# A change to a kernel

A Trainium2 kernel in raw Bass. Each change is traced through the code before it is run; then its result is given, and at the end why.

## The inputs

From the reference program:

~~~python
D_MODEL = 1024
BATCH = 1
SEQ = 512
DEPTH = 1
DEC_BATCH = 8
DEC_SEQ = 1
PAST_LEN = 2048
PAGE_SIZE = 128
D_MIX = 2 * D_MODEL
D_ATTN = D_MIX // 2
D_SSM = D_MIX - D_ATTN
MLA_HEADS = 8
QK_NOPE = 128
QK_ROPE = 64
V_HEAD = D_ATTN // MLA_HEADS
Q_RANK = 384
KV_RANK = 256
ROPE_THETA = 10000.0
SOFTMAX_SCALE = (QK_NOPE + QK_ROPE) ** -0.5
SSD_HEADDIM = 64
SSD_HEADS = D_SSM // SSD_HEADDIM
SSD_GROUPS = 2
HEADS_PER_GROUP = SSD_HEADS // SSD_GROUPS
D_STATE = 128
CONV_W = 4
CONV_DIM = D_SSM + 2 * SSD_GROUPS * D_STATE
CHUNK = 128
Q_BLOCK = 128
EPS = 1e-6
NEG_BIG = -1e30
SPLIT_POINTS = (Q_RANK,
                Q_RANK + KV_RANK,
                Q_RANK + KV_RANK + QK_ROPE,
                Q_RANK + KV_RANK + QK_ROPE + D_ATTN,
                Q_RANK + KV_RANK + QK_ROPE + D_ATTN + D_SSM,
                Q_RANK + KV_RANK + QK_ROPE + D_ATTN + D_SSM + CONV_DIM)
D_IN_PROJ = SPLIT_POINTS[-1] + SSD_HEADS
kernel_name = 'hymba_mla_ssd_decode_step'
~~~

The reference program's inputs, by name, type and shape:

~~~text
x_prompt: float32 [1, 512, 1024]
x_sample: float32 [8, 1, 1024]
cache_ckv: float32 [1, 160, 128, 256]
cache_krope: float32 [1, 160, 128, 64]
state_conv: float32 [1, 8, 3, 1536]
state_ssm: float32 [1, 8, 16, 64, 128]
page_table: int32 [8, 16]
norm_pre: float32 [1, 1024]
w_in: float32 [1, 1024, 4304]
q_a_norm: float32 [1, 384]
w_q_b: float32 [1, 384, 1536]
kv_a_norm: float32 [1, 256]
w_uk: float32 [1, 256, 8, 128]
w_uv: float32 [1, 256, 8, 128]
conv_w: float32 [1, 4, 1536]
conv_b: float32 [1, 1536]
dt_bias: float32 [1, 16]
a_log: float32 [1, 16]
d_skip: float32 [1, 16]
ssm_norm: float32 [1, 1024]
w_out: float32 [1, 2048, 1024]
norm_post: float32 [1, 1024]
~~~

## The kernel

This version passes the check below. Parts that the changes do not touch are left out, as marked.

~~~python
import concourse.bass as bass
from concourse import mybir
from contextlib import ExitStack
F = mybir.dt.float32
R = mybir.dt.float32r
I32 = mybir.dt.int32
ALU = mybir.AluOpType
ACT = mybir.ActivationFunctionType
AX = mybir.AxisListType
P = 128
D = 1024
NT, NB = 512, 8
TT = NT + NB
HALF = TT // 2
KD = D // P
H, NOPE, ROPE, VH = 8, 128, 64, 128
QR, KVR = 384, 256
SH, HD, GR, NS = 16, 64, 2, 128
CH, NCH = 128, 4
XT = 12
PAST, PAGE = 2048, 128
NPAGE = PAST // PAGE
PHYS = 160
SCALE = (NOPE + ROPE) ** -0.5
EPS = 1e-6
NEG = -1e30
TILES = ([("qa", k) for k in range(3)] + [("c", k) for k in range(2)] + [("kd", 0)]
         + [("z", k) for k in range(4)] + [("x", k) for k in range(XT)] + [("z", k) for k in range(4, 16)])
ITEMS = ([("in", j) for j in range(10)] + [("qb", j) for j in range(6)] + [("in", j) for j in range(10, 34)]
         + [("out", h, m, k, 1 - k if h == 0 else k) for h in range(2) for m in range(8) for k in range(2)])
NIN = 40
UNIT0, _u = [], 0
for _it in ITEMS:
    UNIT0.append(_u)
    _u += {"in": 2, "qb": 4, "out": _it[3] if _it[0] == "out" else 0}[_it[0]]
UNIT0.append(_u)
NIN_UNITS = UNIT0[NIN]
NSTEP = 2 * NPAGE
SLOT = [divmod(16 * 19 + 3 + 32 * n // 3, 16) for n in range(NSTEP)]
VSLOT = [divmod(min(16 * 19 + 32 * (n + 1) // 3 + 10, 16 * NIN - 1), 16) for n in range(NSTEP - 1)]
C_PRE, C_QA, C_KV, C_CW, C_CB, C_D, C_SN, C_PN = 0, 8, 11, 13, 61, 73, 81, 89
NCOL = 97
M_ID, M_ONE, M_TRI, M_MQ, M_ML = range(5)
T_E0, T_E1, T_RQ, T_RK = range(4)
NORM_TILES = [8, 3, 2, 4, 4, 16]
NORM_WIDTH = [D, QR, KVR, 512, 512, D]
SQ0 = [sum(NORM_TILES[:i]) for i in range(7)]
SUMS = [3, 2, 1, 0, 0, 12]
SUM0 = [sum(SUMS[:i]) for i in range(7)]
INV0 = [0, 2, 4, 6, 6, 6]
SHARE = 5
NOUT = 16
TOT0 = [0, 2, 4, 6, 6, 7]
RING = [("k", 0), ("k", 1)]
for _h in range(H):
    RING += [("t", _h, 0), ("t", _h, 1)] + ([("k", _h + 2)] if _h + 2 < H else []) + [("t", _h, 2), ("t", _h, 3)]
RING_AT = {use: n for n, use in enumerate(RING)}
FIRST_NEEDS = {(NIN, 0): 13, (NIN, 6): 14, (NIN, 7): 15, (NIN + 1, 7): 16}
GROUP_SCALE = {4: (0, 1), 5: (2, 3), 6: (4, 5), 7: (6, 7)}
SSM_HIGH = {5: (0, 1), 6: (2, 3), 7: (4, 5), 8: (6, 7)}
SSM_LOW = {5: (0,), 6: (1, 2), 7: (3, 4), 8: (5, 6, 7)}
GROUP_AT = {3: 0, 5: 1}
NDEC = 6
QUADS = {-1: (0, 1), 0: (2, 3), 1: (4,), 2: (5,), 3: (6,), 4: (7, 8), 5: (9, 10), 6: (11, 12), 7: (13, 14)}
STORES = {0: 0, 1: 1, 3: 2, 4: 3, 5: 4, 6: 5, 7: 6}
(X_KR, X_DT, X_AC, X_ACT, X_CK, X_RQ, X_QL, X_SELF) = (1, 2, 3, 4, 5, 6, 10, 11)
ZT = {}
XI = {}
for _i, _it in enumerate(ITEMS[:NIN]):
    if _it[0] == "in" and TILES[_it[1]][0] in "zx":
        (ZT if TILES[_it[1]][0] == "z" else XI)[TILES[_it[1]][1]] = _i
TB = TT * 4
A_, B_, C_, D_, K_ = 0, 16 * TB, 32 * TB, 44 * TB, 56 * TB
F_ = K_ + 4 * TB
G_ = F_ + 24576
H_ = G_ + 36864
def build(nc, a):
    ctx = ExitStack()
    BASE = (nc.sbuf_base + 63) // 64 * 64
    def at(name, shape, dt, off):
        return nc.alloc_sbuf_tensor_at(name, shape, dt, offset=BASE + off).ap()
    def sem(name):
        return ctx.enter_context(nc.semaphore(name))
    xw_hi = at("xw_hi", [P, KD, TT], R, A_)
    xw_lo = at("xw_lo", [P, KD, TT], R, A_ + 8 * TB)
    xdt = at("xdt", [P, NCH, D], F, A_)
    st = at("st", [P, NCH, D], F, A_ + 16384)
    w_raw, w_hi, w_lo = [], [], []
    z = at("z", [P, 16, TT], F, B_)
    mix_hi = at("mix_hi", [P, 16, TT], R, B_)
    cosT = at("cosT", [P, TT], F, B_ + 4 * TB)
    sinT = at("sinT", [P, TT], F, B_ + 5 * TB)
    r_q = at("r_q", [P, TT], F, B_ + 6 * TB)
    r_kv = at("r_kv", [P, TT], F, B_ + 7 * TB)
    rot = at("rot", [P, 4, P], F, B_ + 8 * TB)
    dtw = at("dtw", [P, 6, 80], F, B_ + 9 * TB)
    sel = at("sel", [NB, GR, P], F, B_ + 10 * TB)
    cktok = at("cktok", [NB, KVR], F, B_ + 10 * TB + 1024)
    acT = at("acT", [64, P], F, B_ + 11 * TB)
    dsT = at("dsT", [32, NB], F, B_ + 11 * TB + 512)
    dsample = at("dsample", [NB, 32], F, B_ + 11 * TB + 544)
    aexp = at("aexp", [P, SH], F, B_ + 11 * TB + 704)
    w_ukT = at("w_ukT", [P, H, KVR], F, B_ + 12 * TB)
    xbc = at("xbc", [P, XT, TT], F, C_)
    sqa = at("sqa", [P, 4, TT], F, C_ + 6 * TB)
    first = at("first", [P, 6, TT], F, C_)
    qn_hi = at("qn_hi", [P, 3, TT], R, C_ + 6 * TB)
    qn_lo = at("qn_lo", [P, 3, TT], R, C_ + 9 * TB)
    mixlo_s = at("mixlo_s", [P, 8, TT], R, C_)
    bcs = [at(f"bcs{s}", [P, 4, NS], F, C_ + (8 + s) * TB) for s in range(2)]
    xraw = at("xraw", [P, KD, TT], F, D_)
    sqb = at("sqb", [P, 4, TT], F, D_ + 8 * TB)
    q = at("q", [P, XT, TT], F, D_)
    mixlo_a = at("mixlo_a", [P, 8, TT], R, D_)
    outp = ([at(f"outp{m}", [P, TT], F, D_ + (8 + m) * TB) for m in range(4)]
            + [at(f"outp{m}", [P, TT], F, K_ + (m - 4) * TB) for m in range(4, 8)])
    ckv = at("ckv", [P, 2, TT], F, K_)
    krz = [at("krz0", [P, TT], F, K_ + 2 * TB), at("krz1", [P, TT], F, K_ + 3 * TB)]
    for s, o, step in ((0, F_, 8192), (1, F_ + 4096, 8192), (2, A_, 4096), (3, A_ + 12288, 4096), (4, A_ + 24576, 4096)):
        w_raw.append(at(f"w_raw{s}", [P, 1024], F, o))
        w_hi.append(at(f"w_hi{s}", [P, 1024], R, o + step))
        w_lo.append(at(f"w_lo{s}", [P, 1024], R, o + 2 * step if s < 4 else C_ + 10 * TB))
    v = at("v", [P, NCH, H * VH], F, F_)
    pt = at("pt", [P, 1280], F, F_ + 16384)
    ea = at("ea", [P, 2, NT - CH], F, F_ + 21504)
    page = at("page", [P, 4, 4, 576], F, G_)
    dec = ([at(f"dec{k}", [P, NT], F, G_ + 24576 + 2048 * k) for k in range(4)]
           + [at("dec4", [P, NT], F, H_), at("dec5", [P, NT], F, H_ + 5 * TB)])
    cbt = at("cbt", [P, GR, NT], F, G_ + 16384)
    btok = at("btok", [P, NCH, GR, NS], F, G_ + 20480)
    hring = [at("hring0", [P, 8, NS], F, G_ + 32768), at("hring1", [P, 8, NS], F, G_ + 20480)]
    stS = at("stS", [P, XT, 3, NB], F, H_ + 5 * TB)
    cvs = at("cvs", [P, 2, XT, NB], F, H_ + 5 * TB + 1152)
    kn = at("kn", [P, 2, NT], F, G_ + 10240)
    pr = at("pr", [P, 2, 1280], F, G_)
    w_uv = [at(f"w_uv{s}", [P, 2, 512], F, G_ + 4096 * s) for s in range(2)]
    w_uk = at("w_uk", [P, 2, 2, NOPE], F, G_ + 14336)
    xres_g = at("xres_g", [P, 7, TT], F, G_)
    r_pre = at("r_pre", [P, TT], F, H_)
    xres_u = at("xres_u", [P, TT], F, H_ + TB)
    u = [at("u0", [P, TT], F, H_ + TB), at("u1", [P, TT], F, H_ + 2 * TB)]
    sq = [at("sq0", [P, TT], F, H_ + 3 * TB), at("sq1", [P, TT], F, H_ + 4 * TB)]
    xdte = [at("xdte0", [P, 512], F, H_ + 3 * TB), at("xdte1", [P, 512], F, H_ + 4 * TB)]
    sqs = at("sqs", [P, TT], F, H_ + 5 * TB)
    psm = at("psm", [P, 2, P], F, H_ + 3 * TB)
    ptb = at("ptb", [P, 2, P], F, H_ + 4 * TB)
    o_lat = at("o_lat", [P, KVR], F, H_ + 5 * TB)
    o = H_ + 6 * TB
    small = {}
    for name, shape in (("cm", [P, 5, P]), ("cols", [P, NCOL]), ("rows", [P, 2, SH]), ("qlp", [P, 2, NB, 32]),
                        ("qrl", [P, NB, 32]), ("qru", [P, NB, 32]), ("ckbc", [P, 2, KVR]), ("olT", [P, 2, 2, P]),
                        ("xlast", [P, XT, 11]), ("dtt", [P, 80]), ("nacum", [P, 64]), ("toend", [P, 64]),
                        ("ealast", [P, 64]), ("nmh", [P, 2, NPAGE + 1]), ("alpha", [P, NSTEP]), ("rs", [P, NSTEP]), ("lsum", [P, 2]), ("epsc", [P, 1]), ("nmx", [P, 8]),
                        ("rsum", [P, 8]), ("rg", [P, 4])):
        n = 4
        for s in shape[1:]:
            n *= s
        small[name] = at(name, shape, F, o)
        if name == "qlp":
            dxs = at("dxs", [P, 2, 8, NB], F, o)
            prod = at("prod", [P, NS], F, o + 512)
            xb = at("xb", [P, 4, NS], F, o + 1024)
        if name == "ckbc":
            yt = at("yt", [P, NT], F, o)
            rdiag = at("rdiag", [P, NT], F, o)
        if name == "olT":
            gacc = [at("gacc0", [P, NT], F, o), at("gacc1", [P, NT], F, H_ + 5 * TB)]
        if name == "qru":
            ys = at("ys", [P, 8, NB], F, o)
            gs = at("gs", [P, 8, NB], F, o + 256)
            gq = at("gq", [P, 8, NB], F, o + 512)
            gsum = at("gsum", [P, GR, NB], F, o + 768)
        o += (n + 31) // 32 * 32
    ident_r, mask_r = at("ident_r", [P, P], R, A_ + 32768), at("mask_r", [P, P], R, o)
    ptab = at("ptab", [1, NB * NPAGE], I32, o)
    o += 512
    assert BASE + o <= nc.sbuf_usable_end, (BASE + o, nc.sbuf_usable_end)
    cm, cols, rows, qlp, qrl, qru = (small[k] for k in ("cm", "cols", "rows", "qlp", "qrl", "qru"))
    ckbc, olT, xlast, dtt, nacum, toend, ealast = (small[k] for k in ("ckbc", "olT", "xlast", "dtt", "nacum", "toend", "ealast"))
    nmh, alpha, rs, lsum, epsc, nmx, rsum = (small[k] for k in ("nmh", "alpha", "rs", "lsum", "epsc", "nmx", "rsum"))
    rg = small["rg"]
    def col(c):
        return cols[:, c:c + 1]
    pm = ctx.enter_context(nc.psum_tensor("pm", [P, 4, 512], F))
    px = ctx.enter_context(nc.psum_tensor("px", [P, 4, 512], F))
    ac_dram = nc.dram_tensor("ac_dram", [NCH, SH, CH], F, kind="Internal").ap()
    ds_dram = nc.dram_tensor("ds_dram", [2, SH, NB], F, kind="Internal").ap()
    bc_dram = nc.dram_tensor("bc_dram", [4 * NB, NS], F, kind="Internal").ap()
    s_const = sem("const_loaded")
    s_x = [sem(f"x_loaded{k}") for k in range(4)]
    s_wl = [sem(f"w_loaded{s}") for s in range(5)]
    s_uk = sem("w_ukT_loaded")
    s_pt = sem("page_table_loaded")
    s_pl = [sem(f"page_loaded{s}") for s in range(4)]
    s_out = sem("stored")
    s_acd, s_dsd, s_bcd = sem("acum_in_dram"), sem("dts_in_dram"), sem("bc_in_dram")
    s_dx, s_sts = sem("dx_loaded"), sem("conv_state_loaded")
    s_ea, s_bcs = [sem(f"ea_loaded{s}") for s in range(2)], [sem(f"bcs_loaded{s}") for s in range(2)]
    s_ssm, s_xr, s_cv = sem("final_state_stored"), sem("x_reloaded"), sem("conv_tail_stored")
    s_acb = [sem(f"acb_loaded{s}") for s in range(NDEC)]
    s_hl, s_hst = [sem(f"state_loaded{s}") for s in range(2)], [sem(f"state_stored{s}") for s in range(2)]
    a_mask, p_gt, a_gt, v_gr, a_gd, p_gb = (sem("mask_rounded"), sem("group_totals_full"),
                                                   sem("group_totals_rooted"), sem("group_factors_done"),
# ... lines 204 to 232 left out
    g_sqg, g_gm = sem("group_squares_added"), sem("ssm_normed")
    p_x, p_b, p_cb, p_st, p_y = sem("xs_transposed"), sem("b_transposed"), sem("cb_full"), sem("state_full"), sem("y_full")
    p_bct, p_v, p_os, p_ring = sem("bc_transposed"), sem("v_full"), sem("o_sample_full"), sem("ring_full")
    p_s, p_o = sem("s_full"), sem("o_full")
    s_cols, s_rot, s_rows = sem("cols_loaded"), sem("rotations_loaded"), sem("rows_loaded")
    halves = [slice(0, HALF), slice(HALF, TT)]
    def slot(i):
        return i % 2 if i < NIN else (i - NIN + 2) % 5
    def loaded(i):
        if i < NIN:
            return 16 * (i // 2 + 1)
        return 16 * ((i - NIN) // 5 + 1 + (NIN // 2 if slot(i) < 2 else 0))
    def bank(use):
        return 1 + RING_AT[use] % 2
    def steps(i, r=None):
        return [n for n, (item, k) in enumerate(SLOT) if item == i and r in (None, k // 8)]
    def sums(i, r):
        return [n for n, (item, k) in enumerate(VSLOT) if item == i and k // 8 == r]
    def poff(qb):
        return P * qb * (qb + 1) // 2
    def toff(kb):
        return 512 * kb - P * kb * (kb - 1) // 2
    block = ctx.enter_context(nc.Block())
    @block.sync
    def _(sp):
        def load_item(i):
# ... lines 259 to 263 left out
            elif i >= NIN:
                sp.wait_ge(p_y, 8)
            elif i >= 2:
                sp.wait_ge(v_wlo, i - 1)
# ... lines 268 to 305 left out
        def load_dxs():
            for k in range(2):
                for hh in range(2):
                    sp.dma_start(dxs[64 * hh:64 * hh + 64, k, :, :],
                                 ds_dram[k].rearrange("(t u) b -> u t b", u=2)[hh].partition_broadcast(64)).then_inc(s_dx, 16)
        def load_acb(h):
            if h >= NDEC:
                sp.wait_ge(p_y, (h - NDEC) // 2 + 1)
            sp.dma_start(dec[h % NDEC].rearrange("p (c l) -> p c l", c=NCH),
                         ac_dram[:, h, :].partition_broadcast(P)).then_inc(s_acb[h % NDEC], 16)
        def load_ea(t):
            if t >= 2:
                sp.wait_ge(v_y, t - 1)
            for hh in range(2):
                sp.dma_start(ea[64 * hh:64 * hh + 64, t % 2, :].rearrange("p (c l) -> p c l", c=NCH - 1),
                             ac_dram[1:NCH, 2 * t + hh, :].partition_broadcast(64)).then_inc(s_ea[t % 2], 16)
        def load_uk(h):
            if h >= 2:
                sp.wait_ge(p_ring, RING_AT["k", h - 2] + 1)
            sp.dma_start(w_uk[:, h % 2], a["w_uk"][:, h]).then_inc(s_ukl[h % 2], 16)
        def load_state(b):
            if b >= 2:
                sp.wait_ge(s_hst[b % 2], 16 * (b // 2))
                sp.wait_ge(v_dot, 8 * (b - 1))
            sp.dma_start(hring[b % 2], a["ssm_state"][b]).then_inc(s_hl[b % 2], 16)
        def load_bcs(b):
            if b >= 2:
                sp.wait_ge(v_dot, 8 * (b - 1))
                sp.wait_ge(g_h, 2 * (b - 1))
            sp.dma_start(bcs[b % 2], bc_dram.rearrange("(k b) n -> b k n", b=NB)[b].partition_broadcast(P))\
              .then_inc(s_bcs[b % 2], 16)
        def store_state(b):
            sp.wait_ge(g_h, 2 * b + 2)
            sp.dma_start(a["o_ssms"][b], hring[b % 2]).then_inc(s_hst[b % 2], 16)
# ... lines 340 to 413 left out
        def store_out(h, m):
            if m < SHARE:
                sp.wait_ge(v_fin, SHARE * h + m + 1)
            else:
                sp.wait_ge(g_fin, (8 - SHARE) * h + m - SHARE + 1)
            sp.dma_start(a["o_y"][:, m, halves[h]], outp[m][:, halves[h]]).then_inc(s_out, 16)
# ... lines 420 to 430 left out
    def _(act):
        def hi(i):
            s, n = slot(i), 768 if ITEMS[i][0] == "qb" else 1024
            act.wait_ge(s_wl[s], loaded(i))
            if i >= NIN + 5 and ITEMS[i - 5][3] == 0:
                act.wait_ge(p_half, (i - 5 - NIN) // 2 + 1)
            elif i >= NIN + 5:
                act.wait_ge(p_acc, UNIT0[i - 4])
            elif i >= NIN + 3:
                act.wait_ge(p_o, 4 * H)
            elif i >= NIN:
                act.wait_ge(p_y, 8)
            elif i >= 2:
                act.wait_ge(p_acc, UNIT0[i - 1])
            act.activation(w_hi[s][:, 0:n], w_raw[s][:, 0:n], ACT.Copy).then_inc(a_whi, 1)
        def square(inst, j, src):
            n, width = SQ0[inst] + j, NT if inst in (3, 4) else TT
            if inst == 0:
                act.activation((sqa, sqb)[j // 4][:, j % 4, :], src, ACT.Square).then_inc(a_sq, 1)
                return
            if inst in (3, 4):
                t = n - SQ0[3]
                act.wait_ge(p_st, 2 * NCH)
                if t >= 2:
                    act.wait_ge(g_sqg, (1, 1, 2, 3, 4, 4)[t - 2])
            else:
                need = SUM0[inst] + (max(j - 2, 1) if j >= 2 else 0)
                if need:
                    act.wait_ge(g_sq, need)
            act.activation(sq[n % 2][:, 0:width], src, ACT.Square).then_inc(a_sq, 1)
        def out_square(j):
            h, m = j // 8, j % 8
            if j == 0:
                act.wait_ge(g_sqg, 6)
            if m >= 2:
                act.wait_ge(g_sq, SUM0[5] + 6 * h + max(m - 2, 1))
            elif h:
                act.wait_ge(p_ss, 7)
            act.activation(sq[(SQ0[5] + j) % 2][:, halves[h]], pm[:, UNIT0[NIN + 2 * j] % 4, 0:HALF], ACT.Square).then_inc(a_sq, 1)
        def out_root(h):
            act.wait_ge(p_ss, 7 + h)
            act.activation(r_pre[:, halves[h]], px[:, h, 0:HALF], ACT.Sqrt, bias=epsc, scale=1.0 / D).then_inc(a_rt, 1)
        def root(inst, dst):
            for h in range(2):
                act.wait_ge(p_ss, (2 * inst if inst < 5 else 6) + h + 1)
                act.activation(dst[:, halves[h]], px[:, h, 0:HALF], ACT.Sqrt, bias=epsc, scale=1.0 / NORM_WIDTH[inst])\
                   .then_inc(a_rt, 1)
        def group_root(g):
            act.wait_ge(p_gt, g + 1)
            act.activation(rg, px[:, 3, 4 * g:4 * g + 4], ACT.Sqrt, bias=epsc, scale=1.0 / NORM_WIDTH[3 + g]).then_inc(a_gt, 1)
        def group_diagonal(g):
            act.wait_ge(v_gr, g + 1)
            if g:
                act.wait_ge(p_gb, g)
            for c in range(NCH):
                act.activation(rdiag[:, P * c:P * c + P], cm[:, M_ID, :], ACT.Copy, scale=rg[:, c:c + 1]).then_inc(a_gd, 1)
        def group_copy(g):
            act.wait_ge(p_gb, g + 1)
            act.activation((r_pre, sqs)[g][:, 0:NT], pm[:, 0, :], ACT.Copy).then_inc(a_gb, 1)
        def tap(t):
            act.wait_ge(v_ev, UNIT0[XI[t]] + 2)
            if t >= 2:
                act.wait_ge(a_silu, t - 1)
            act.activation(u[t % 2][:, 0:NT], xbc[:, t, 0:NT], ACT.Copy, scale=col(C_CW + 4 * t + 3)).then_inc(a_tap, 1)
        def silu_x(t):
            act.wait_ge(v_conv, t + 1)
            act.wait_ge(g_last, t + 1)
            act.activation(xbc[:, t, 0:NT], u[t % 2][:, 0:NT], ACT.Silu, bias=col(C_CB + t)).then_inc(a_silu, 1)
        def silu_z(t):
            act.wait_ge(v_ev, UNIT0[ZT[t]] + 2)
            act.activation(z[:, t, :], z[:, t, :], ACT.Silu).then_inc(a_zs, 1)
        def copy_ptb(n):
            act.wait_ge(p_tr, n + 1)
            if n >= 2:
                act.wait_ge(p_pn, n - 1)
            act.activation(ptb[:, n % 2, :], px[:, 2, 0:P], ACT.Copy).then_inc(a_ptb, 1)
        def sample_exp(n):
            g, p = n // NPAGE, n % NPAGE
            act.wait_ge(v_smx, n + 1)
            act.activation(alpha[:, n:n + 1], nmh[:, g, p:p + 1], ACT.Exp, bias=nmh[:, g, p + 1:p + 2], scale=-1.0)\
               .then_inc(a_prob, 1)
            if n >= 2:
                act.wait_ge(p_tr, n - 1)
            act.activation(psm[:, n % 2, :], px[:, n % 2, 0:P], ACT.Exp, bias=nmh[:, g, p + 1:p + 2],
                           accum_out=rs[:, n:n + 1]).then_inc(a_prob, 1)
        act.wait_ge(g_init, 7)
        act.activation(rsum[:, 0:1], epsc, ACT.Sqrt)
        act.wait_ge(s_cols, 16)
        def x_high(k):
            act.wait_ge(s_x[k // 2], 16)
            act.activation(xw_hi[:, k, :], xraw[:, k, :], ACT.Copy, scale=col(C_PRE + k)).then_inc(a_xhi, 1)
        def first_hi(i):
            act.wait_ge(s_wl[i], 16)
            for part in range(2):
                c = slice(512 * part, 512 * part + 512)
                act.activation(w_hi[i][:, c], w_raw[i][:, c], ACT.Copy).then_inc(a_whi, 1)
# ... lines 527 to 585 left out
        copy_ptb(NSTEP - 1)
        def decays(h):
            act.wait_ge(g_acm, h + 1)
            for c in range(NCH):
                act.activation(dec[h % NDEC][:, CH * c:CH * c + CH], dec[h % NDEC][:, CH * c:CH * c + CH], ACT.Exp,
                               bias=nacum[:, SH * c + h:SH * c + h + 1]).then_inc(a_dec, 1)
        def state_decay(n):
            b = n // 2
            act.wait_ge(s_hl[b % 2], 16 * (b // 2 + 1))
            for t in range(4 * (n % 2), 4 * (n % 2) + 4):
                act.activation(hring[b % 2][:, t, :], hring[b % 2][:, t, :], ACT.Copy, scale=dxs[:, 1, t, b:b + 1]).then_inc(a_h, 1)
        def gated_square(t):
            act.wait_ge(g_gate, t + 1)
            square(3 + t // 4, t % 4, xbc[:, t, 0:NT])
        def exp_ea(t):
            act.wait_ge(s_ea[t % 2], 32 * (t // 2 + 1))
            act.activation(ea[:, t % 2, :], ea[:, t % 2, :], ACT.Exp).then_inc(a_ea, 1)
        def copy_v(n):
            act.wait_ge(p_v, n + 1)
            act.activation(v[:, n % 4, 512 * (n // 4):512 * (n // 4) + 512], pm[:, 2 + n % 2, :], ACT.Copy).then_inc(a_v, 1)
        def copy_k(h):
            act.wait_ge(p_ring, RING_AT["k", h] + 1)
            if h >= 2:
                act.wait_ge(p_s, 4 * (h - 1))
            act.activation(kn[:, h % 2, :], pm[:, bank(("k", h)), :], ACT.Copy).then_inc(a_ring, 1)
        def exps(h, b):
# ... lines 612 to 616 left out
            act.activation(pr[:, h % 2, i0:i0 + n], px[:, n_ % 3, 0:n], ACT.Exp, bias=nmx[:, k:k + 1], accum_out=rsum[:, k:k + 1])\
               .then_inc(a_p, 1)
        def copy_pt(h, b):
            act.wait_ge(p_ring, RING_AT["t", h, b] + 1)
            if h:
                act.wait_ge(p_o, 4 * h + b - 3)
            act.activation(pt[:, toff(b):toff(b) + 512 - P * b], pm[:, bank(("t", h, b)), 0:512 - P * b], ACT.Copy)\
               .then_inc(a_ring, 1)
        def mix_high(h):
            act.wait_ge(v_mix, h + 1)
            act.activation(mix_hi[:, h, :], u[h % 2], ACT.Copy).then_inc(a_mhi, 1)
        def ssm_high(t):
            act.wait_ge(g_gm, t + 1)
            act.activation(mix_hi[:, 8 + t, 0:NT], xbc[:, t, 0:NT], ACT.Copy, scale=col(C_SN + t)).then_inc(a_shi, 1)
# ... lines 631 to 634 left out
        for k in range(2):
            act.wait_ge(p_b, k + 1)
            act.activation(btok[:, 2 * k:2 * k + 2], px[:, k, :].rearrange("p (c g n) -> p c g n", c=2, g=2), ACT.Copy)\
               .then_inc(a_cp, 1)
        for g in range(2):
            act.wait_ge(p_cb, g + 1)
            act.activation(cbt[:, g, :], px[:, 2 + g, :], ACT.Copy).then_inc(a_cp, 1)
        for t in range(12, 16):
            silu_z(t)
        act.wait_ge(v_cs, 1)
        act.activation(xbc[:, 0:8, NT:TT], cvs[:, 0, 0:8], ACT.Silu).then_inc(a_cvs, 1)
        act.activation(cvs[:, 1], cvs[:, 0], ACT.Silu).then_inc(a_cvs, 1)
        for n in range(8):
            copy_v(n)
            if n == 4:
                act.wait_ge(p_bct, 1)
                act.activation(u[1][0:32, 0:P], px[0:32, 3, 0:P], ACT.Copy).then_inc(a_bct, 1)
                act.wait_ge(s_dx, 64)
                act.activation(dxs[:, 1], dxs[:, 1], ACT.Exp).then_inc(a_dx, 1)
            if n >= 4:
                decays(n - 4)
        exp_ea(0)
        exp_ea(1)
        copy_k(0)
        copy_k(1)
        for s in range(-1, H):
            h = s + 1
            for b in range(4):
                if h < H:
                    exps(h, b)
                if s >= 0 and b >= 2:
                    copy_pt(s, b - 2)
                if b == 1 and 1 <= s <= 4:
                    gated_square(2 * s - 2)
                if b == 1 and 1 <= s <= 3:
                    decays(4 * s)
                if b == 2 and 1 <= s <= 3:
                    decays(4 * s + 1)
            if s < 0:
                for n in QUADS[s]:
                    state_decay(n)
                continue
            if s in GROUP_AT:
                group_root(GROUP_AT[s])
            if s - 1 in GROUP_AT:
                group_diagonal(GROUP_AT[s - 1])
            if s + 2 < H:
                copy_k(s + 2)
            if 1 <= s <= 3:
                exp_ea(2 * s)
            if s:
                mix_high(s - 1)
            state_decay(QUADS[s][0])
            copy_pt(s, 2)
            copy_pt(s, 3)
            if s - 1 in GROUP_AT:
                group_copy(GROUP_AT[s - 1])
            if 1 <= s <= 3:
                decays(4 * s + 2)
                exp_ea(2 * s + 1)
                decays(4 * s + 3)
            if 1 <= s <= 4:
                gated_square(2 * s - 1)
            for n in QUADS[s][1:]:
                state_decay(n)
            if 5 <= s:
                hi(NIN + s - 5)
            for t in SSM_HIGH.get(s, ()):
                ssm_high(t)
        state_decay(15)
        for t in SSM_HIGH[8]:
            ssm_high(t)
        mix_high(H - 1)
        hi(NIN + 3)
        for i in range(NIN, len(ITEMS)):
            if i + 4 < len(ITEMS):
                hi(i + 4)
            if ITEMS[i][3] == 1:
                act.wait_ge(p_acc, UNIT0[i + 1])
                out_square((i - NIN) // 2)
            if i == NIN + 4:
                act.wait_ge(p_tot, 1)
                act.activation(r_pre[:, 0:GR * NB], px[:, 0, 0:GR * NB], ACT.Sqrt, bias=epsc, scale=1.0 / 512).then_inc(a_rt, 1)
            if i == NIN + 6:
                act.wait_ge(v_sn, 1)
                act.activation(mix_hi[:, 8:16, NT:TT], gs, ACT.Copy).then_inc(a_mhi, 1)
            if i == NIN + NOUT + 3:
                out_root(0)
        out_root(1)
    @block.vector
    def _(dve):
        order = [0]
        def link(ins):
            order[0] += 1
            ins.then_inc(v_order, 1)
            dve.wait_ge(v_order, order[0])
        def lo(i):
            s, n = slot(i), 768 if ITEMS[i][0] == "qb" else 1024
            dve.wait_ge(a_whi, i + 3)
            dve.tensor_tensor(w_lo[s][:, 0:n], w_raw[s][:, 0:n], w_hi[s][:, 0:n].bitcast(F), ALU.subtract)\
               .then_inc(v_wlo, 1)
        def evac(i):
            it = ITEMS[i]
            for r in range(UNIT0[i + 1] - UNIT0[i]):
                due = [(SLOT[n], sample_max, n) for n in steps(i, r)] + [(VSLOT[n], sample_sum, n) for n in sums(i, r)]
                for _, do, n in sorted(due, key=lambda d: d[0]):
                    do(n)
                    if do is sample_sum and n == NPAGE:
                        sample_out_t(0)
                n, h = UNIT0[i] + r, r % 2
                dve.wait_ge(p_acc, n + 1)
                src = pm[:, n % 4, 0:HALF]
# ... lines 747 to 756 left out
        def inverse(inst, r, parts=(0, 1)):
            for h in parts:
                x = r[:, halves[h]]
                dve.wait_ge(a_rt, TOT0[inst] + h + 1)
                dve.reciprocal(x, x).then_inc(v_r, 1)
                dve.wait_ge(v_r, INV0[inst] + h + 1)
# ... lines 763 to 815 left out
        def sample_out_t(g):
            dve.wait_ge(p_pv, g + 1)
            dve.tensor_copy(olT[:, :, g, :], px[:, 2, KVR:2 * KVR].rearrange("p (r n) -> p r n", r=2)).then_inc(v_ol, 1)
        dve.wait_ge(s_cols, 16)
        def x_low(k):
            dve.wait_ge(a_xhi, k + 1)
            dve.scalar_tensor_tensor(xw_lo[:, k, :], xraw[:, k, :], col(C_PRE + k), xw_hi[:, k, :].bitcast(F),
                                     ALU.mult, ALU.subtract).then_inc(v_xlo, 1)
# ... lines 824 to 949 left out
        def head_wide(x, c, g):
            return x[:, SH * c + 8 * g:SH * c + 8 * g + 8].unsqueeze(2).to_broadcast([P, 8, HD])
        def wide(x):
            return x.rearrange("p (h e) -> p h e", e=HD)
        def scaled_x(n):
            c, g = n // 2, n % 2
            dve.wait_ge(p_x, n + 1)
            dve.tensor_tensor(wide(xdt[:, c, 512 * g:512 * g + 512]), wide(pm[:, n % 2, :]), head_wide(dtt, c, g), ALU.mult)\
               .then_inc(v_xdt, 1)
        def state(n):
# ... lines 960 to 968 left out
            dve.wait_ge(v_st, n + 1)
        def head(h):
            dve.wait_ge(a_dec, NCH * (h + 1))
            dve.wait_ge(a_cp, 4)
            dve.tensor_tensor(dec[h % NDEC], dec[h % NDEC], cbt[:, h // 8, :], ALU.mult).then_inc(v_dm, 1)
        def y_pair(t):
            dve.wait_ge(p_y, t + 1)
            dve.wait_ge(a_ea, t + 1)
            link(dve.scalar_tensor_tensor(xbc[:, t, 0:NT], xbc[:, t, 0:NT], col(C_D + t), px[:, 3, :], ALU.mult, ALU.add))
            link(dve.tensor_tensor(yt[:, CH:NT], pm[:, 0, CH:NT], ea[:, t % 2, :], ALU.mult))
            dve.tensor_tensor(xbc[:, t, CH:NT], xbc[:, t, CH:NT], yt[:, CH:NT], ALU.add).then_inc(v_y, 1)
        def dots(n):
            b, g = n // 2, n % 2
            dve.wait_ge(g_h, n + 1)
            for t in range(4 * g, 4 * g + 4):
                if n or t:
                    dve.wait_ge(v_dot, 8 * b + t)
                dve.tensor_tensor_reduce(out=prod, in0=hring[b % 2][:, t, :], in1=bcs[b % 2][:, 2 + g, :],
                                         scale=1.0, scalar=0.0, op0=ALU.mult, op1=ALU.add,
                                         accum_out=ys[:, t, b:b + 1]).then_inc(v_dot, 1)
# ... lines 989 to 1005 left out
        def row_max(h, b):
            n = 4 * h + b
            x = px[:, n % 3, :]
            dve.wait_ge(p_s, n + 1)
            dve.tensor_reduce(nmx[:, 4 * (h % 2) + b:4 * (h % 2) + b + 1], x[:, 0:P * (b + 1)], AX.X, ALU.max,
                              negate=True).then_inc(v_m, 1)
        def inverse_sum(h, b):
            dve.wait_ge(a_p, 4 * h + b + 1)
            k = 4 * (h % 2) + b
            dve.reciprocal(rsum[:, k:k + 1], rsum[:, k:k + 1]).then_inc(v_rs, 1)
        def gated(h):
            b = u[h % 2]
            if h == 1:
                dve.wait_ge(s_bcd, 16)
            link(dve.tensor_copy(b[:, NT:TT], z[:, h, NT:TT]))
            dve.wait_ge(p_o, 4 * h + 4)
            dve.tensor_tensor(b[:, 0:NT], pm[:, 3, :], z[:, h, 0:NT], ALU.mult).then_inc(v_mix, 1)
        def mix_low(h):
            dve.wait_ge(a_mhi, h + 1)
            dve.tensor_tensor(mixlo_a[:, h, :], u[h % 2], mix_hi[:, h, :].bitcast(F), ALU.subtract).then_inc(v_mlo, 1)
        def ssm_low(t):
            dve.wait_ge(a_shi, t + 1)
            dve.scalar_tensor_tensor(mixlo_s[:, t, 0:NT], xbc[:, t, 0:NT], col(C_SN + t), mix_hi[:, 8 + t, 0:NT].bitcast(F),
                                     ALU.mult, ALU.subtract).then_inc(v_mlo, 1)
        def group_inverse(g):
            dve.wait_ge(a_gt, g + 1)
            dve.reciprocal(rg, rg).then_inc(v_gr, 1)
        for n in range(2 * NCH):
            scaled_x(n)
            if n == 2:
                sample_conv()
            if n:
                state(n - 1)
        dve.wait_ge(a_cvs, 2)
        dve.wait_ge(a_dx, 1)
        dve.tensor_tensor(dxs[:, 0], xbc[:, 0:8, NT:TT], dxs[:, 0], ALU.mult).then_inc(v_dx, 1)
        state(2 * NCH - 1)
        for h in range(4):
            head(h)
        dve.wait_ge(p_os, 1)
        dve.tensor_tensor(z[:, 0:H, NT:TT], z[:, 0:H, NT:TT], px[:, 3, 128:192].rearrange("p (h b) -> p h b", h=H), ALU.mult)\
           .then_inc(v_os, 1)
        dve.wait_ge(v_os, 1)
        for s in range(-1, H):
            h = s + 1
            for b in range(4):
                if h < H:
                    row_max(h, b)
                if b == 0 and 1 <= s <= 4:
                    y_pair(2 * s - 1)
                if h < H and b >= 2:
                    inverse_sum(h, b - 2)
            if h < H:
                inverse_sum(h, 2)
                inverse_sum(h, 3)
            if s < 0:
                continue
            if s - 1 in GROUP_AT:
                group_inverse(GROUP_AT[s - 1])
            if 1 <= s <= 3:
                head(4 * s)
                head(4 * s + 1)
            for n in QUADS[s - 1][-1:] if s else QUADS[-1]:
                dots(n)
            if s:
                mix_low(s - 1)
            if s <= 3:
                y_pair(2 * s)
            for t in SSM_LOW.get(s, ()):
                ssm_low(t)
            for n in QUADS[s][:-1]:
                dots(n)
            if 1 <= s <= 3:
                head(4 * s + 2)
                head(4 * s + 3)
            gated(s)
            if 5 <= s:
                lo(NIN + s - 5)
        dots(14)
        for t in SSM_LOW[8]:
            ssm_low(t)
        mix_low(H - 1)
        dots(15)
        def finish(h, m):
            x = outp[m][:, halves[h]]
            dve.wait_ge(v_ev, NIN_UNITS + 8 * h + m + 1)
            dve.tensor_tensor(x, x, r_pre[:, halves[h]], ALU.mult).then_inc(v_scaled, 1)
        def residual(h, m):
            x = outp[m][:, halves[h]]
            dve.wait_ge(v_scaled, SHARE * h + m + 1)
            dve.tensor_tensor(x, x, (xres_g[:, m] if m < 7 else xres_u)[:, halves[h]], ALU.add).then_inc(v_fin, 1)
        lo(NIN + 3)
        for i in range(NIN, len(ITEMS)):
            if i + 4 < len(ITEMS):
                lo(i + 4)
            _, h, m, kk, _ = ITEMS[i]
            if i == NIN + 2:
                sample_gate()
            if kk == 1:
                dve.wait_ge(a_sq, SQ0[5] + 8 * h + m + 1)
                dve.tensor_scalar(outp[m][:, halves[h]], pm[:, UNIT0[i] % 4, 0:HALF], col(C_PN + m), None, ALU.mult)\
                    .then_inc(v_ev, 1)
            if i == NIN + 5:
                sample_norm()
            if i == NIN + NOUT + 4:
                inverse(5, r_pre, (0,))
                dve.wait_ge(s_xr, 32)
            done = i - NIN - NOUT - 5
            if 0 <= done < SHARE:
                finish(0, done)
                residual(0, done)
        inverse(5, r_pre, (1,))
        for m in range(SHARE + 1):
            if m < SHARE:
                finish(1, m)
            if m:
                residual(1, m - 1)
    @block.gpsimd
    def _(pool):
        pool.memset(epsc, EPS).then_inc(g_init, 1)
        pool.memset(lsum, 1.0).then_inc(g_init, 1)
# ... lines 1127 to 1135 left out
        def total(inst):
            for j in range(SUMS[inst]):
                pool.wait_ge(a_sq, SQ0[inst] + j + 2)
                if j == 0 and inst:
                    pool.wait_ge(p_ss, 2 * inst if inst < 5 else 6)
                if SUM0[inst] + j:
# ... lines 1142 to 1154 left out
        def masked(h):
            pool.wait_ge(s_acb[h % NDEC], 16 * (h // NDEC + 1))
            x = dec[h % NDEC].rearrange("p (c l) -> p c l", c=NCH)
            pool.tensor_tensor(x, x, cm[:, M_ML:M_ML + 1, :].to_broadcast([P, NCH, CH]), ALU.add).then_inc(g_acm, 1)
# ... lines 1159 to 1169 left out
        def norm(h, b):
            pool.wait_ge(v_rs, 4 * h + b + 1)
            x = pr[:, h % 2, poff(b):poff(b) + P * (b + 1)]
            k = 4 * (h % 2) + b
            pool.tensor_scalar(x, x, rsum[:, k:k + 1], 0.0, ALU.mult, ALU.add).then_inc(g_n, 1)
        def gate(t):
            pool.wait_ge(v_y, t + 1)
            pool.wait_ge(a_zs, 16)
            pool.tensor_tensor(xbc[:, t, 0:NT], xbc[:, t, 0:NT], z[:, 8 + t, 0:NT], ALU.mult).then_inc(g_gate, 1)
        def add_square(t):
            if t % 4 == 0:
                return
            pool.wait_ge(a_sq, SQ0[3] + t + 1)
            n = 3 * (t // 4) + t % 4 - 1
            if n % 3:
                pool.wait_ge(g_sqg, n)
            pool.tensor_tensor(gacc[t // 4], sq[SQ0[3] % 2][:, 0:NT] if t % 4 == 1 else gacc[t // 4], sq[(SQ0[3] + t) % 2][:, 0:NT], ALU.add)\
                .then_inc(g_sqg, 1)
        def group_scale(t):
            pool.wait_ge(a_gb, t // 4 + 1)
            pool.tensor_tensor(xbc[:, t, 0:NT], xbc[:, t, 0:NT], (r_pre, sqs)[t // 4][:, 0:NT], ALU.mult).then_inc(g_gm, 1)
        def state_update(n):
            b, g = n // 2, n % 2
            quad = [P, 4, NS]
            if n == 0:
                pool.wait_ge(v_dx, 1)
            pool.wait_ge(s_bcs[b % 2], 16 * (b // 2 + 1))
            if n:
                pool.wait_ge(g_h, n)
            pool.tensor_tensor(xb, bcs[b % 2][:, g:g + 1, :].to_broadcast(quad),
                               dxs[:, 0, 4 * g:4 * g + 4, b:b + 1].to_broadcast(quad), ALU.mult).then_inc(g_xb, 1)
            pool.wait_ge(g_xb, n + 1)
            pool.wait_ge(a_h, 4 * n + 4)
            x = hring[b % 2][:, 4 * g:4 * g + 4, :]
            pool.tensor_tensor(x, x, xb, ALU.add).then_inc(g_h, 1)
        for s in range(-1, H):
            h = s + 1
            for b in range(4):
                if h < H:
                    norm(h, b)
                if b == 1 and 1 <= s <= 4:
                    gate(2 * s - 1)
            if s < 0:
                for n in QUADS[s]:
                    state_update(n)
                continue
            if 1 <= s <= 2:
                masked(4 * s + 4)
                masked(4 * s + 5)
            state_update(QUADS[s][0])
            if 1 <= s <= 4:
                add_square(2 * s - 2)
            if s <= 3:
                gate(2 * s)
            for n in QUADS[s][1:]:
                state_update(n)
            if s <= 2:
                masked(4 * s + 6)
                masked(4 * s + 7)
            if 1 <= s <= 4:
                add_square(2 * s - 1)
            for t in GROUP_SCALE.get(s, ()):
                group_scale(t)
        state_update(15)
        def out_add(h, j):
            hs = halves[h]
            pool.wait_ge(a_sq, SQ0[5] + 8 * h + j + 2)
            if j == 0:
                pool.wait_ge(p_ss, 6)
            pool.wait_ge(g_sq, SUM0[5] + 6 * h + j)
            pool.tensor_tensor(sqs[:, hs], sq[SQ0[5] % 2][:, hs] if j == 0 else sqs[:, hs],
                               sq[(SQ0[5] + j + 1) % 2][:, hs], ALU.add).then_inc(g_sq, 1)
        def out_finish(h, m):
            x, n = outp[m][:, halves[h]], (8 - SHARE) * h + m - SHARE
            if m == SHARE:
                pool.wait_ge(s_xr, 32)
                pool.wait_ge(v_r, INV0[5] + h + 1)
                pool.wait_ge(v_ev, NIN_UNITS + 8 * h + 8)
            pool.tensor_tensor(x, x, r_pre[:, halves[h]], ALU.mult).then_inc(g_scaled, 1)
            pool.wait_ge(g_scaled, n + 1)
            pool.tensor_tensor(x, x, (xres_g[:, m] if m < 7 else xres_u)[:, halves[h]], ALU.add).then_inc(g_fin, 1)
        for i in range(NIN, NIN + NOUT):
            m = (i - NIN) // 2
            if i % 2 and 1 <= m <= 6:
                out_add(0, m - 1)
        for m in range(SHARE, 8):
            out_finish(0, m)
        for j in range(6):
            out_add(1, j)
        for m in range(SHARE, 8):
            out_finish(1, m)
    @block.tensor
    def _(pe):
        def three(out, wl, wh, xl, xh, start, stop):
            pe.matmul(out, wl, xh, start=start, stop=False)
            pe.matmul(out, wh, xl, start=False, stop=False)
            return pe.matmul(out, wh, xh, start=False, stop=stop)
        def project(i):
            it, s = ITEMS[i], i % 2
            place = {SLOT[n][1]: n for n in steps(i)}
# ... lines 1270 to 1354 left out
        def o_lat_t(g):
            pe.wait_ge(v_ol, 2 * g + 1)
            for r in range(2):
                last = pe.transpose(px[:, 2, KVR + P * r:KVR + P * r + P], o_lat[:, P * r:P * r + P], cm[:, M_ID, :])
            last.then_inc(p_pv, 1)
# ... lines 1360 to 1464 left out
        def y_pair(t):
            g = t // 4
            pe.wait_ge(v_dm, 2 * t + 2)
            pe.wait_ge(v_st, 2 * NCH)
            pe.wait_ge(v_xdt, 2 * NCH)
            if t:
                pe.wait_ge(v_y, t)
            if t == 6:
                pe.wait_ge(a_gt, 1)
            for c in range(NCH):
                for hh in range(2):
                    h = 2 * t + hh
                    pe.matmul(px[64 * hh:64 * hh + 64, 3, CH * c:CH * c + CH], xdt[:, c, HD * h:HD * h + HD],
                              dec[h % NDEC][:, CH * c:CH * c + CH], start=True, stop=True)
            for c in range(1, NCH):
                last = pe.matmul(pm[:, 0, CH * c:CH * c + CH], st[:, c - 1, P * t:P * t + P],
                                 xbc[:, 10 + g, CH * c:CH * c + CH], start=True, stop=True)
            last.then_inc(p_y, 1)
        def ring_bank(use):
            n = RING_AT[use]
            if n >= 2:
                pe.wait_ge(a_ring, n - 1)
            return pm[:, 1 + n % 2, :]
        def group_totals(g):
            pe.wait_ge(v_y, (6, 8)[g])
            pe.wait_ge(g_sqg, 3 * g + 3)
            for c in range(NCH):
                last = pe.matmul(px[:, 3, 4 * g + c:4 * g + c + 1], gacc[g][:, P * c:P * c + P], cm[:, M_ONE, 0:1], start=True, stop=True)
            last.then_inc(p_gt, 1)
        def group_spread(g):
            pe.wait_ge(v_y, 8)
            pe.wait_ge(a_gd, NCH * (g + 1))
            if g:
                pe.wait_ge(a_gb, g)
            pe.matmul(pm[:, 0, :], cm[:, M_ONE, :], rdiag, start=True, stop=True).then_inc(p_gb, 1)
        def keys(h):
            out = ring_bank(("k", h))
            pe.wait_ge(s_ukl[h % 2], 16 * (h // 2 + 1))
            for r in range(2):
                last = pe.matmul(out, w_uk[:, h % 2, r, :], ckv[:, r, 0:NT], start=r == 0, stop=r == 1)
            last.then_inc(p_ring, 1)
# ... lines 1506 to 1515 left out
        def probs_t(h, kb):
            out = ring_bank(("t", h, kb))
            for qb in range(kb, 4):
                pe.wait_ge(g_n, 4 * h + qb + 1)
                i0 = poff(qb) + P * kb
                last = pe.transpose(out[:, P * (qb - kb):P * (qb - kb) + P], pr[:, h % 2, i0:i0 + P], cm[:, M_ID, :])
            last.then_inc(p_ring, 1)
        def outs(h, kb):
            pe.wait_ge(a_ring, RING_AT["t", h, kb] + 1)
            if kb == 0:
                if h:
                    pe.wait_ge(v_mix, h)
            pe.matmul(pm[:, 3, P * kb:NT], v[:, kb, VH * h:VH * h + VH], pt[:, toff(kb):toff(kb) + NT - P * kb],
                      start=kb == 0, stop=kb == 3).then_inc(p_o, 1)
        xs_t(0)
        xs_t(1)
        for n in range(2 * NCH):
            values_up(n)
            state(n)
            if n + 2 < 2 * NCH:
                xs_t(n + 2)
            if n == 3:
                pe.wait_ge(a_cvs, 2)
                pe.wait_ge(a_cp, 4)
                pe.transpose(px[0:32, 3, 0:P], cvs[:, 1, 8:12, :], cm[:, M_ID, :]).then_inc(p_bct, 1)
        pe.wait_ge(v_xdt, 2 * NCH)
        keys(0)
        pe.wait_ge(a_v, 7)
        keys(1)
        pe.wait_ge(a_bct, 1)
        for h in range(H):
            for r in range(2):
                last = pe.matmul(px[:, 3, 128 + NB * h:128 + NB * h + NB], w_uv[h // 4][:, r, VH * (h % 4):VH * (h % 4) + VH],
                                 olT[:, r, :, :].rearrange("p g (j k) -> p (g j) k", j=4)[:, :, h],
                                 start=r == 0, stop=r == 1)
        last.then_inc(p_os, 1)
        pe.wait_ge(v_st, 2 * NCH)
        pe.wait_ge(a_mask, 2)
        scores(0)
        pe.wait_ge(v_os, 1)
        pe.wait_ge(a_v, 8)
        for h in range(H):
            if h + 1 < H:
                scores(h + 1)
            probs_t(h, 0)
            probs_t(h, 1)
            if h in GROUP_AT:
                group_totals(GROUP_AT[h])
            if h + 2 < H:
                keys(h + 2)
            outs(h, 0)
            if h < 4:
                y_pair(2 * h)
            probs_t(h, 2)
            outs(h, 1)
            probs_t(h, 3)
            if h - 1 in GROUP_AT:
                group_spread(GROUP_AT[h - 1])
            outs(h, 2)
            outs(h, 3)
            if h < 4:
                y_pair(2 * h + 1)
        for i in range(NIN, len(ITEMS)):
            s, (_, h, m, kk, k2) = slot(i), ITEMS[i]
            n = UNIT0[i]
            pe.wait_ge(v_wlo, i + 1)
            if kk == 0 and n >= NIN_UNITS + 4:
                pe.wait_ge(v_ev, n - 3)
            if (h, m, kk) == (1, 0, 1):
                pe.wait_ge(v_mlo, 17)
            xl = (mixlo_a, mixlo_s)[k2]
            for k in range(8):
                if (i, k) in FIRST_NEEDS:
                    pe.wait_ge(v_mlo, FIRST_NEEDS[i, k])
                c = slice(P * k, P * k + P)
                last = three(pm[:, n % 4, 0:HALF], w_lo[s][:, c], w_hi[s][:, c], xl[:, k, halves[h]],
                             mix_hi[:, 8 * k2 + k, halves[h]], kk == 0 and k == 0, kk == 1 and k == 7)
            last.then_inc(p_acc if kk == 1 else p_half, 1)
            if i == NIN + 3:
                pe.wait_ge(v_gs, 1)
                pe.matmul(px[:, 0, 0:GR * NB], cm[:, M_ONE, :], gsum.rearrange("p g b -> p (g b)"), start=True, stop=True)\
                  .then_inc(p_tot, 1)
            if i == NIN + NOUT + 2:
                out_norm_total(0)
        out_norm_total(1)
    return ctx
def laid_out(x_prompt, x_sample, cache_ckv, cache_krope, state_conv, state_ssm, page_table, norm_pre, w_in,
             q_a_norm, w_q_b, kv_a_norm, w_uk, w_uv, conv_w, conv_b, dt_bias, a_log, d_skip, ssm_norm, w_out,
             norm_post):
    import numpy as np
    f = np.float32
    out = {}
    def tiles(m):
        return m.reshape(-1, P, m.shape[-1]).transpose(1, 0, 2)
    out["xT"] = tiles(np.concatenate([x_prompt[0], x_sample[:, 0]]).T)
    w = w_in[0]
# ... lines 1612 to 1623 left out
    def columns(vec):
        return vec.reshape(-1, P).T
# ... lines 1626 to 1655 left out
    out["cosT"] = np.tile(np.cos(ang), (4, 1)).astype(f)
    out["sinT"] = np.tile(np.sin(ang), (4, 1)).astype(f)
# ... lines 1658 to 1663 left out
OUTS = {"o_y": (P, 8, TT), "o_ckv": (P, 2, TT), "o_kr": (ROPE, TT), "o_xlast": (P, XT, 11), "o_tail": (NB, 2, 1536),
        "o_ssm": (NS, D), "o_ssms": (NB, P, 8, NS)}
def kernel(**inputs):
# ... lines 1667 to 1672 left out
    a = {k: nc.dram_tensor(f"in_{k}", x.shape, mybir.dt.from_np(x.dtype), kind="ExternalInput").ap()
         for k, x in arrays.items()}
    for k, shape in OUTS.items():
        a[k] = nc.dram_tensor(k, shape, F, kind="ExternalOutput").ap()
    build(nc, a).close()
    got = run_bass_kernel_spmd(nc, [{f"in_{k}": x for k, x in arrays.items()}], core_ids=[0]).results[0]
    def rows_of(x):
        return x.transpose(2, 1, 0).reshape(x.shape[2], -1)
# ... lines 1681 to 1688 left out
~~~

## The check

Each version is built for the chip and then run in the instruction-level simulator with its race detector on. The run must end, and the outputs must be finite and agree with the reference within bounds. A version can fail by a data race, a semaphore race, a deadlock, NaN or inf, wrong values, a read of memory that it has not written, or a refusal by the build. The simulator fills memory that was never written with NaN and refuses most reads of bytes that still belong to an earlier tile. The race detector takes semaphore waits and drains, with what follows from them, as order. Queue order serves between TensorE's matmuls and transposes, except in the row-tile case below; on another engine it does not order a compute instruction's write after an earlier compute instruction's read, whatever the distance. It also counts as data races, when nothing orders them, two engines on one PSUM bank and 32-partition quadrant, reads included; two matmuls from different row tiles of one tiling mode into one bank and quadrant; and two Pool instructions in which different Q7 cores both read or both write the same 16 partitions, the cores being counted from each operand's start partition. A wait on an engine's compute instruction covers its earlier compute instructions. Most reads of SBUF or PSUM bytes last written under another tensor's name are refused, padding included.

## Change 1, to the kernel above

~~~diff
--- before.py
+++ after.py
@@ -56,9 +56,9 @@
     RING += [("t", _h, 0), ("t", _h, 1)] + ([("k", _h + 2)] if _h + 2 < H else []) + [("t", _h, 2), ("t", _h, 3)]
 RING_AT = {use: n for n, use in enumerate(RING)}
 FIRST_NEEDS = {(NIN, 0): 13, (NIN, 6): 14, (NIN, 7): 15, (NIN + 1, 7): 16}
-GROUP_SCALE = {4: (0, 1), 5: (2, 3), 6: (4, 5), 7: (6, 7)}
-SSM_HIGH = {5: (0, 1), 6: (2, 3), 7: (4, 5), 8: (6, 7)}
-SSM_LOW = {5: (0,), 6: (1, 2), 7: (3, 4), 8: (5, 6, 7)}
+GROUP_SCALE = {4: (0, 1), 5: (2, 3), 6: (4, 5, 6), 7: (7,)}
+SSM_HIGH = {5: (0, 1), 6: (2, 3), 7: (4, 5, 6, 7)}
+SSM_LOW = {5: (0, 1), 6: (2, 3), 7: (4, 5, 6), 8: (7,)}
 GROUP_AT = {3: 0, 5: 1}
 NDEC = 6
 QUADS = {-1: (0, 1), 0: (2, 3), 1: (4,), 2: (5,), 3: (6,), 4: (7, 8), 5: (9, 10), 6: (11, 12), 7: (13, 14)}
@@ -126,6 +126,7 @@
     page = at("page", [P, 4, 4, 576], F, G_)
     dec = ([at(f"dec{k}", [P, NT], F, G_ + 24576 + 2048 * k) for k in range(4)]
            + [at("dec4", [P, NT], F, H_), at("dec5", [P, NT], F, H_ + 5 * TB)])
+    rdiag = at("rdiag", [P, NT], F, G_ + 24576)
     cbt = at("cbt", [P, GR, NT], F, G_ + 16384)
     btok = at("btok", [P, NCH, GR, NS], F, G_ + 20480)
     hring = [at("hring0", [P, 8, NS], F, G_ + 32768), at("hring1", [P, 8, NS], F, G_ + 20480)]
@@ -162,7 +163,6 @@
             xb = at("xb", [P, 4, NS], F, o + 1024)
         if name == "ckbc":
             yt = at("yt", [P, NT], F, o)
-            rdiag = at("rdiag", [P, NT], F, o)
         if name == "olT":
             gacc = [at("gacc0", [P, NT], F, o), at("gacc1", [P, NT], F, H_ + 5 * TB)]
         if name == "qru":
@@ -479,6 +479,7 @@
             act.wait_ge(p_gt, g + 1)
             act.activation(rg, px[:, 3, 4 * g:4 * g + 4], ACT.Sqrt, bias=epsc, scale=1.0 / NORM_WIDTH[3 + g]).then_inc(a_gt, 1)
         def group_diagonal(g):
+            act.wait_ge(p_y, 8)
             act.wait_ge(v_gr, g + 1)
             if g:
                 act.wait_ge(p_gb, g)
@@ -670,40 +671,37 @@
                     decays(4 * s)
                 if b == 2 and 1 <= s <= 3:
                     decays(4 * s + 1)
+                if b == 0 and s - 1 in GROUP_AT:
+                    group_diagonal(GROUP_AT[s - 1])
             if s < 0:
                 for n in QUADS[s]:
                     state_decay(n)
                 continue
             if s in GROUP_AT:
                 group_root(GROUP_AT[s])
-            if s - 1 in GROUP_AT:
-                group_diagonal(GROUP_AT[s - 1])
             if s + 2 < H:
                 copy_k(s + 2)
-            if 1 <= s <= 3:
-                exp_ea(2 * s)
+            if s - 1 in GROUP_AT:
+                group_copy(GROUP_AT[s - 1])
             if s:
                 mix_high(s - 1)
-            state_decay(QUADS[s][0])
-            copy_pt(s, 2)
-            copy_pt(s, 3)
-            if s - 1 in GROUP_AT:
-                group_copy(GROUP_AT[s - 1])
             if 1 <= s <= 3:
                 decays(4 * s + 2)
+            copy_pt(s, 2)
+            if 1 <= s <= 3:
+                decays(4 * s + 3)
+                exp_ea(2 * s)
+            copy_pt(s, 3)
+            for t in SSM_HIGH.get(s, ()):
+                ssm_high(t)
+            for n in QUADS[s]:
+                state_decay(n)
+            if 1 <= s <= 3:
                 exp_ea(2 * s + 1)
-                decays(4 * s + 3)
             if 1 <= s <= 4:
                 gated_square(2 * s - 1)
-            for n in QUADS[s][1:]:
-                state_decay(n)
             if 5 <= s:
                 hi(NIN + s - 5)
-            for t in SSM_HIGH.get(s, ()):
-                ssm_high(t)
-        state_decay(15)
-        for t in SSM_HIGH[8]:
-            ssm_high(t)
         mix_high(H - 1)
         hi(NIN + 3)
         for i in range(NIN, len(ITEMS)):
@@ -1060,31 +1058,30 @@
                 inverse_sum(h, 3)
             if s < 0:
                 continue
-            if s - 1 in GROUP_AT:
-                group_inverse(GROUP_AT[s - 1])
+            if s in GROUP_AT:
+                group_inverse(GROUP_AT[s])
             if 1 <= s <= 3:
                 head(4 * s)
                 head(4 * s + 1)
-            for n in QUADS[s - 1][-1:] if s else QUADS[-1]:
-                dots(n)
             if s:
                 mix_low(s - 1)
+            for n in QUADS[s - 1] if s else QUADS[-1]:
+                dots(n)
+            if 1 <= s <= 3:
+                head(4 * s + 2)
+                head(4 * s + 3)
             if s <= 3:
                 y_pair(2 * s)
             for t in SSM_LOW.get(s, ()):
                 ssm_low(t)
-            for n in QUADS[s][:-1]:
-                dots(n)
-            if 1 <= s <= 3:
-                head(4 * s + 2)
-                head(4 * s + 3)
             gated(s)
             if 5 <= s:
                 lo(NIN + s - 5)
-        dots(14)
         for t in SSM_LOW[8]:
             ssm_low(t)
         mix_low(H - 1)
+        dots(13)
+        dots(14)
         dots(15)
         def finish(h, m):
             x = outp[m][:, halves[h]]
@@ -1563,14 +1560,14 @@
                 group_totals(GROUP_AT[h])
             if h + 2 < H:
                 keys(h + 2)
+            if h - 1 in GROUP_AT:
+                group_spread(GROUP_AT[h - 1])
             outs(h, 0)
             if h < 4:
                 y_pair(2 * h)
             probs_t(h, 2)
             outs(h, 1)
             probs_t(h, 3)
-            if h - 1 in GROUP_AT:
-                group_spread(GROUP_AT[h - 1])
             outs(h, 2)
             outs(h, 3)
             if h < 4:
~~~

### Trace

1. Hunks in order.
   - Tables: `GROUP_SCALE`, `SSM_HIGH` and `SSM_LOW` are redistributed. `SSM_HIGH` loses key 8, `SSM_LOW[8]` becomes `(7,)`, and `QUADS` is not edited.
   - `rdiag` moves from the `ckbc` bytes to `G_ + 24576`, which are the bytes of `dec0`.
   - `group_diagonal` gains `act.wait_ge(p_y, 8)`.
   - Scalar loop: `group_diagonal` goes to b == 0. `group_copy`, `decays`, `exp_ea`, `ssm_high` and the `state_decay` calls of s=0 to 7 are reordered. The tail `state_decay(15)` and the loop over `SSM_HIGH[8]` are removed.
   - Vector loop: `group_inverse` comes one s earlier. The `dots` of `QUADS[s - 1]` are taken whole, with 13, 14 and 15 at the tail. `head` precedes `y_pair(2 * s)`.
   - Tensor loop: `group_spread` moves before `outs(h, 0)`; it writes pm bank 0.

2. Does the new `rdiag` collide with live bytes? It spans G_+24576 to G_+26624.
   - `dec0` holds heads 0, 6 and 12, and head 12 is read by tensor `y_pair(6)`. The added wait for `p_y` 8 covers `y_pair(7)` and so `y_pair(6)`.
   - The next buffers are clear: `hring[1]` ends at G_+24576, `xres_g` ends at G_+14560, and `hring[0]` begins at G_+32768.
   - Scalar writes all four 128-column parts before the matmul reads them (`a_gd` 4). The second fill waits for `p_gb` 1. Name and order both hold.

3. Can the wait for `p_y` 8 at s=4, b=0 hang? It follows `exps(5, 0)`, whose scores come from `scores(5)` in tensor iteration h=4, after `y_pair(7)` at the end of h=3. `y_pair(7)` needs `v_dm` 16, from heads 14 and 15 at Vector s=3, whose decays Scalar issues at s=3. It closes.

4. Group 0 chain.
   - Tensor h=3 `group_totals(0)` needs `v_y` 6 (Vector s=3, b=0) and `g_sqg` 3 (Pool s=2).
   - Scalar s=3 `group_root(0)` raises `a_gt`, Vector s=3 `group_inverse(0)` raises `v_gr`, and Scalar s=4 builds the diagonal.
   - Tensor h=4 `group_spread(0)` waits for `v_y` 8, so Vector has finished reading pm bank 0. Scalar `group_copy(0)` follows `p_gb` 1.
   - Group 1 repeats this at 5, 5 and 6. `rg` is rewritten by `group_root(1)` only after `p_gt` 2. That matmul is issued after `group_spread(0)`, which waited for `a_gd` 4, so the old reads of `rg` are over.

5. Do the counts in `FIRST_NEEDS` still match the order of `v_mlo`?
   - Through s=4: four `mix_low`, count 4.
   - s=5: mix 4, ssm 0 and 1, count 7.
   - s=6: mix 5, ssm 2 and 3, count 10.
   - s=7: mix 6 is 11, then ssm 4, 5 and 6 are 12, 13 and 14. Tail: ssm 7 is 15, mix 7 is 16.
   - The table asks 13 at k=0 (ssm 0 to 5 done), 14 at k=6, 15 at k=7, and 16 for the last attention tile. All match.

6. State pipeline, first and middle trips.
   - s=-1: Scalar does 0 and 1, giving `a_h` 8; Pool's `state_update(1)` needs 4·1+4 = 8.
   - s=0: 2 and 3, giving 16.
   - s=4: 7 and 8, giving 36. Batch 4 has its buffer freed by `dots(5)`, done at Vector s=3.
   - s=5: 9 and 10. Batch 5 needs `v_dot` 32, from `dots(7)` at Vector s=5. There it comes after `mix_low(4)`, whose `a_mhi` 5 Scalar has already raised at s=5. That closes. The order of loads on the sync queue is left out.

7. Before s=7, can the later `state_decay` starve Pool? At s=1, Pool's `state_update(4)` now waits until Scalar has done `copy_pt(1, 2)`, `exp_ea(2)` and `copy_pt(1, 3)`. Those need tensor `probs_t(1, 2)` and `probs_t(1, 3)` and the ea load, which waits for `v_y` 1. None needs Pool's later `gate(2)`. The trip completes.

8. Last trip, s=7. Scalar's order after the `copy_pt` calls is now
   `for t in SSM_HIGH.get(s, ()): ssm_high(t)` with t = 4, 5, 6, 7, and only then
   `for n in QUADS[s]: state_decay(n)` with n = 13, 14.
   - `ssm_high(7)` opens with `act.wait_ge(g_gm, t + 1)`, that is `g_gm` 8.
   - The eighth `g_gm` increment is `group_scale(7)`, which `GROUP_SCALE` puts at Pool s=7 and nowhere else. Pool s=6 ends with 4, 5 and 6, leaving `g_gm` at 7.
   - Pool's order at s=7 is `state_update(13)`, `state_update(14)`, then `group_scale(7)`.
   - `state_update(13)` has `pool.wait_ge(a_h, 4 * n + 4)`, that is 56.
   - Scalar has by then done states 0 to 12: 13 · 4 = 52. The next four increments come from `state_decay(13)`, behind `ssm_high(7)` in Scalar's own stream.
   
   Scalar waits for Pool's `group_scale(7)`, and Pool waits for Scalar's `state_decay(13)`. The Trainium skill's architecture overview says each engine has its own instruction stream and synchronizes with the others only through semaphores. Its PSUM page describes the Scalar, Vector and GpSimd queues as strict FIFO, so neither engine can step past its wait. This is a closed cycle on every schedule.

9. Was the cycle open before? The old Scalar issued `state_decay(QUADS[s][0])` and the remaining ones ahead of `ssm_high` at s=7, and t=7 there waited until after s=7's Pool work. Old `ssm_high(6)` and `ssm_high(7)` came after `state_decay(15)`. The reorder therefore creates the cycle.

10. The removed tail gives a second stop. `QUADS` ends at 14, so the printed loops call `state_decay` for 0 to 14 only: 15 · 4 = 60 increments of `a_h`. Pool keeps `state_update(15)` after its loop, and it waits for 64. No printed line replaces the deleted `state_decay(15)`. Lines 631 to 634 are left out but stand before the decode-state loop; batch 7's buffer is not loaded until `v_dot` 48, so a call there could not take its place. Even without the cycle of step 8, Pool would stop here. Vector's `dots(15)`, which waits for `g_h` 16, and `store_state(7)` would stop with it.

11. Is anything met before s=7? The rewritten `ssm_low(t)` overwrites `xbc` tile t through `mixlo_s`, behind `a_shi` t+1, so `ssm_high`'s read is finished. `group_copy(1)` writes `sqs` over `gacc[1]` after `p_gb` 2, which lies behind `group_totals(1)` on the tensor queue. No race appears in the printed lines.

12. Weighing: the certain fault met first is the Scalar–Pool cycle at s=7 (`g_gm` 8 against `a_h` 56). The missing four increments for state 15 come next, also certain. The moved buffer, PSUM use and `v_mlo` counts hold. The forecast is that the run stops with engines waiting on each other.

Verdict before the run: it deadlocks (chance of passing: 2 in 100).

### Result

The version deadlocked.

~~~text
DeadlockException: Deadlock detected!
simulate(): machine quiescent with 53 timeline(s) still parked — deadlock:
  core 0 I-1347: parked on SemWait { wait: SyncWait { sync_type: semaphore, id: 197, ant_name: Some("sample_states_done"), wait_mode: sem_ge_imm, wait_value: Some(14), wait_reg: None }, receive_overhead_ns: 0 }
  core 0 I-2444: parked on SemWait { wait: SyncWait { sync_type: semaphore, id: 229, ant_name: Some("ssm_normed"), wait_mode: sem_ge_imm, wait_value: Some(8), wait_reg: None }, receive_overhead_ns: 8 }
  core 0 I-3990: parked on SemWait { wait: SyncWait { sync_type: semaphore, id: 151, ant_name: Some("w_hi_done"), wait_mode: sem_ge_imm, wait_value: Some(45), wait_reg: None }, receive_overhead_ns: 7 }
[cut]
~~~

## Trying a fix

Step 8's cycle: `ssm_normed` 8 is `ssm_high(7)`; `w_hi_done` 45 is `lo(NIN + 2)`, behind Scalar's stop; `sample_states_done` 14 is likely `store_state(6)`. Pool needs `group_scale(7)` before `state_update(13)`, keeping Scalar's new order. Step 10's deleted `state_decay(15)` must return.

~~~diff
--- before.py
+++ after.py
@@ -57,5 +57,5 @@
 RING_AT = {use: n for n, use in enumerate(RING)}
 FIRST_NEEDS = {(NIN, 0): 13, (NIN, 6): 14, (NIN, 7): 15, (NIN + 1, 7): 16}
-GROUP_SCALE = {4: (0, 1), 5: (2, 3), 6: (4, 5, 6), 7: (7,)}
+GROUP_SCALE = {4: (0, 1), 5: (2, 3), 6: (4, 5, 6, 7)}
 SSM_HIGH = {5: (0, 1), 6: (2, 3), 7: (4, 5, 6, 7)}
 SSM_LOW = {5: (0, 1), 6: (2, 3), 7: (4, 5, 6), 8: (7,)}
@@ -703,4 +703,5 @@
             if 5 <= s:
                 hi(NIN + s - 5)
+        state_decay(15)
         mix_high(H - 1)
         hi(NIN + 3)
~~~

`group_scale(7)` at Pool s=6 needs only `a_gb` 2, which Scalar raises at s=6, so `g_gm` reaches 8 before `state_update(13)`. `state_decay(15)` brings `a_h` to 64, and its buffer is already loaded for state 14. The remaining risk is a left-out wait that counts `v_mlo` in the old order: `mix_low(6)` moved from 10 to 11, and `xres_u` shares the bytes of `u[0]`. A pass is likelier than not. Chance of passing: 77 in 100.

The patched version passed the check.

The pass confirms the patch for the check; it was not run on a chip. It cures the fault: `group_scale(7)` now precedes `state_update(13)`, and `a_h` can reach 64. It gives up the split that put `group_scale(7)` in Pool s=7 and restores one deleted call; Scalar's other new order stays. The feared `v_mlo` wait was a guess at left-out lines and caused no failure. No hunk is proven alone.

## Why change 1 failed

The rule, from the code, is that an increment queued behind a wait cannot serve another engine's step on which that wait depends. A second rule is that the increments issued must reach the last count waited for.

In the starting kernel, `state_decay(13)` and `state_decay(14)` stood ahead of the s=7 `ssm_high` calls, and `ssm_high(6)` and `ssm_high(7)` came after `state_decay(15)`.

A chip would hang too: the Trainium skill's page on hangs names an unsatisfiable set of semaphore waits as a cause.

The trace in hindsight. The forecast was right. Step 8 decided it, and its counts hold. Step 10's second fault is real as well, by the count of 60 against 64, though the run stopped before reaching it; the patched version supplies the missing call.

Step 7 is short: "has done `copy_pt(1, 2)`, `exp_ea(2)` and `copy_pt(1, 3)`" leaves out `decays(6)` and `decays(7)`, also ahead at s=1. Their `masked` calls are at Pool s=0, so its conclusion holds.

Step 6 rested partly on the left-out load order of the sync queue. The patched version keeps that order, the moved `rdiag` and the new `v_mlo` order, and its pass bears out steps 2 to 6 for the check.

To carry over. When work is reordered on one engine, check for each wait now placed ahead of an increment whether any step that the wait depends on, directly or through further engines, needs that increment. When a call that increments is deleted, recount the increments against the last count waited for.
